# A change to a kernel

A Trainium2 kernel in Tile for eight cores. Each change is traced through the code before it is run; then its result is given, and at the end why.

## The inputs

From the reference program:

~~~python
D_MODEL = 1024
BATCH = 1
SEQ = 512
DEPTH = 2
CTX_LEN = 256
GRID_W = 64
FOURIER_WIDTH = D_MODEL // 4
N_FOURIER_HEADS = 4
FOURIER_HEAD_DIM = FOURIER_WIDTH // N_FOURIER_HEADS
V_HEAD_DIM = 64
QK_NOPE_DIM = 64
QK_ROPE_DIM = 32
QK_HEAD_DIM = QK_NOPE_DIM + QK_ROPE_DIM
N_MLA_HEADS = (D_MODEL - FOURIER_WIDTH) // V_HEAD_DIM
MLA_WIDTH = N_MLA_HEADS * V_HEAD_DIM
Q_LORA_RANK = 384
KV_LORA_RANK = 128
MIX_WIDTH = FOURIER_WIDTH + MLA_WIDTH
IN_PROJ_WIDTH = FOURIER_WIDTH + Q_LORA_RANK + KV_LORA_RANK + QK_ROPE_DIM
D_FF = 2816
CONV_WIDTH = 3
ROPE_THETA = 10000.0
NORM_EPS = 1e-6
Q_BLOCK = 128
SOFTMAX_SCALE = QK_HEAD_DIM ** -0.5
N_MOD = 6
kernel_name = "hybrid_fourier_mla_convffn_dit"
_drawn_inputs = setup_float32
def setup_float32(seed: int = 0) -> dict:
    key = jax.random.key(0)
    ks = jax.random.split(key, 24)
    f32 = jnp.float32
    def nrm(k, shape, scale):
        return jax.random.normal(k, shape, f32) * scale
    def gain(k, shape):
        return 1.0 + 0.02 * jax.random.normal(k, shape, f32)
    L, D = DEPTH, D_MODEL
    return {
        "x": jax.random.normal(ks[0], (BATCH, SEQ, D), f32),
        "c": jax.random.normal(ks[1], (BATCH, D), f32),
        "ctx": jax.random.normal(ks[2], (BATCH, CTX_LEN, D), f32),
        "c_ctx": jax.random.normal(ks[3], (D,), f32),
        "w_ada": nrm(ks[4], (L, D, N_MOD * D), 0.5 * D ** -0.5),
        "b_ada": nrm(ks[5], (L, N_MOD * D), 0.02),
        "g_mix": gain(ks[6], (L, D)),
        "w_in": nrm(ks[7], (L, D, IN_PROJ_WIDTH), D ** -0.5),
        "w_fourier": nrm(ks[8], (L, FOURIER_WIDTH, FOURIER_WIDTH), FOURIER_WIDTH ** -0.5),
        "b_fourier": nrm(ks[9], (L, FOURIER_WIDTH), 0.02),
        "g_q_a": gain(ks[10], (L, Q_LORA_RANK)),
        "w_q_b": nrm(ks[11], (L, Q_LORA_RANK, N_MLA_HEADS * QK_HEAD_DIM), Q_LORA_RANK ** -0.5),
        "g_kv_a": gain(ks[12], (L, KV_LORA_RANK)),
        "w_kv_b": nrm(ks[13], (L, KV_LORA_RANK, N_MLA_HEADS * (QK_NOPE_DIM + V_HEAD_DIM)), KV_LORA_RANK ** -0.5),
        "w_out": nrm(ks[14], (L, MIX_WIDTH, D), MIX_WIDTH ** -0.5),
        "g_ffn": gain(ks[15], (L, D)),
        "w_up": nrm(ks[16], (L, D, 2 * D_FF), D ** -0.5),
        "w_dw": nrm(ks[17], (L, CONV_WIDTH, 2 * D_FF), CONV_WIDTH ** -0.5),
        "b_dw": nrm(ks[18], (L, 2 * D_FF), 0.02),
        "w_down": nrm(ks[19], (L, D_FF, D), D_FF ** -0.5),
        "g_final": gain(ks[20], (D,)),
    }
def setup_float32(seed=0):
    import zlib
    import numpy as np
    out = dict(_drawn_inputs(seed))
    spreads = {}
    factors = {'ctx': 4.223,
     'g_mix': 8.0,
     'b_fourier': 8.0,
     'g_q_a': 8.0,
     'g_kv_a': 8.0,
     'g_ffn': 6.201,
     'b_dw': 6.966,
     'g_final': 2.95}
    for name, (base, spread) in spreads.items():
        noise = np.random.default_rng([zlib.crc32(name.encode()), seed]).standard_normal(out[name].shape)
        drawn = base * np.exp(spread * noise) if base else spread * noise
        out[name] = __import__('jax').numpy.asarray(drawn.astype(out[name].dtype))
    for name, factor in factors.items():
        out[name] = (out[name] * factor).astype(out[name].dtype)
    return out
def setup_inputs():
    return {k: jnp.asarray(v).astype(jnp.bfloat16) for k, v in setup_float32(0).items()}
~~~

## The kernel

This version passes the check below.

~~~python
import numpy as np
from concourse import mybir, bass
BF = mybir.dt.bfloat16
F16 = mybir.dt.float16
F32 = mybir.dt.float32
FR = mybir.dt.float32r
ALU = mybir.AluOpType
AF = mybir.ActivationFunctionType
AX = mybir.AxisListType
R8 = ("core_a", "core_b", "hbm")
GROUPS = [list(range(8))]
SCALE = 96.0 ** -0.5
EPS = 1e-6
D = 1024
NL, NC = 64, 32
NT = NL + NC
def input_shard_spec():
    return {
        "x": (None, R8, None),
        "ctx": (None, R8, None),
        "w_ada": (None, None, R8),
        "b_ada": (None, R8),
        "w_down": (None, R8, None),
    }
def _tables():
    def dft(n):
        a = 2 * np.pi * ((np.outer(np.arange(n), np.arange(n))) % n) / n
        return np.cos(a), np.sin(a)
    cl, sl = dft(512)
    cc, sc = dft(256)
    cl, sl, cc, sc = cl / 512 ** 0.5, sl / 512 ** 0.5, cc / 16.0, sc / 16.0
    T = np.zeros((8, NT, 8, 192), np.float32)
    for pid in range(8):
        ol = slice(pid * NL, (pid + 1) * NL)
        oc = slice(pid * NC, (pid + 1) * NC)
        for r in range(8):
            rl = slice(r * NL, (r + 1) * NL)
            rc = slice(r * NC, (r + 1) * NC)
            T[pid, 0:NL, r, 0:64] = cl[rl, ol]
            T[pid, 0:NL, r, 64:128] = sl[rl, ol]
            T[pid, NL:NT, r, 128:160] = cc[rc, oc]
            T[pid, NL:NT, r, 160:192] = sc[rc, oc]
    c64, s64 = dft(64)
    BD = np.zeros((128, 2, 128), np.float32)
    for h in range(2):
        b = slice(h * 64, h * 64 + 64)
        BD[b, 0, b] = c64 / 8
        BD[b, 1, b] = -s64 / 8
    rows = np.repeat(np.arange(8), 64).astype(np.float32)
    cols = np.tile(np.arange(64), 8).astype(np.float32)
    inv = 10000.0 ** (-np.arange(8, dtype=np.float32) / 8)
    ang = np.concatenate([rows[:, None] * inv, cols[:, None] * inv], -1)
    cos, sin = np.cos(ang).T, np.sin(ang).T
    c32 = np.concatenate([cos, cos], 0)
    s32 = np.concatenate([-sin, sin], 0)
    TAB = np.zeros((8, 128, 3, NT), np.float32)
    TAB[:, :, 1, NL:] = 1.0
    for pid in range(8):
        o = slice(pid * NL, (pid + 1) * NL)
        for k in range(4):
            q = slice(k * 32, k * 32 + 32)
            TAB[pid, q, 0, 0:NL] = (c32 if k % 2 == 0 else s32)[:, o]
            TAB[pid, q, 0, NL:] = 1.0 if k % 2 == 0 else 0.0
            TAB[pid, q, 1, 0:NL] = c32[:, o]
            TAB[pid, q, 2, 0:NL] = s32[:, o]
    return T.reshape(8, NT, 8 * 192).astype(np.float16), BD.reshape(128, 256).astype(np.float16), TAB.reshape(8, 128, 3 * NT)
def kernel(tc, ins, outs):
    nc = tc.nc
    out = outs[0]
    T_np, BD_np, TAB_np = _tables()
    T_d = nc.inline_tensor(T_np, name="dft_tab")
    BD_d = nc.inline_tensor(BD_np, name="bd_tab")
    TAB_d = nc.inline_tensor(TAB_np, name="rope_tab")
    ID_d = nc.inline_tensor(np.eye(128, dtype=np.float32), name="ident_tab")
    V, S, P, PE, SY = nc.vector, nc.scalar, nc.gpsimd, nc.tensor, nc.sync
    pid = SY.partition_id()
    from contextlib import ExitStack
    with ExitStack() as es:
        wp = es.enter_context(tc.sbuf_pool(name="wp", bufs=1))
        ap = es.enter_context(tc.sbuf_pool(name="ap", bufs=1))
        db = es.enter_context(tc.sbuf_pool(name="db", bufs=2))
        pbig = es.enter_context(tc.psum_pool(name="pbig", bufs=2))
        psm = es.enter_context(tc.psum_pool(name="psm", bufs=4))
        def big():
            return pbig.tile([128, 1024], F32, name="big")
        def sm(dt=F32, n=512):
            return psm.tile([128, n], dt, name="sm")
        warm = wp.tile([128, 512], BF, name="warm")
        V.memset(warm[:], 0.0)
        dmy = wp.tile([1, 8], F32, name="dmy")
        S.activation(dmy[:], warm[0:1, 0:8], AF.Tanh)
        r2 = lambda a: a.flatten().rearrange("(a p) -> a p", p=128)
        cvec = wp.tile([28, 128], BF, name="cvec")
        vec = wp.tile([52, 128], BF, name="vec")
        S.dma_start(out=cvec[0:8, :], in_=r2(ins["c"][:, :]))
        S.dma_start(out=cvec[8:16, :], in_=ins["c_ctx"][:].rearrange("(a p) -> a p", p=128))
        ident = wp.tile([128, 128], F32, name="ident")
        S.dma_start(out=ident[:], in_=ID_d[:, :])
        S.dma_start(out=cvec[16:28, :], in_=r2(ins["b_ada"][:, :]))
        def gate(dma, prod):
            tc.add_manual_dep(dma.ins, prod.ins.name, mybir.DependencyInfo(mybir.DependencyClass.Sync, mybir.DependencyReason.DATA), reason="load after exchange")
        wada = {}
        xin = wp.tile([NT, 1024], BF, name="xin")
        win = {}
        wq = {}
        wkv = {}
        wf = [wp.tile([128, 2, 256], BF, name=f"wf{l}") for l in range(2)]
        wo = {}
        wu = {}
        wd = {}
        dwr = wp.tile([16, 352], BF, name="dwr")
        T = wp.tile([NT, 8, 192], F16, name="T")
        BD = wp.tile([128, 2, 128], F16, name="BD")
        TAB = wp.tile([128, 3, NT], F32, name="TAB")
        def ld(dst, src, g=None):
            d = SY.dma_start(out=dst, in_=src)
            if g is not None:
                gate(d, g)
        def ld_ada(l, g=None):
            wada[l] = wp.tile([128, 8, 768], BF, name="wada")
            a = ins["w_ada"][l].rearrange("(k p) n -> p k n", p=128)
            for k in range(0, 8, 2):
                ld(wada[l][:, k:k + 2, :], a[:, k:k + 2, :], g)
        def ld_win(l, g=None, ks=(0, 2, 4, 6)):
            if 0 in ks:
                win[l] = wp.tile([128, 8, 800], BF, name="win")
            a = ins["w_in"][l].rearrange("(k p) n -> p k n", p=128)
            for k in ks:
                ld(win[l][:, k:k + 2, :], a[:, k:k + 2, :], g)
        def ld_q(l, g=None):
            wq[l] = wp.tile([128, 3, 1152], BF, name="wq")
            wkv[l] = wp.tile([128, 1536], BF, name=f"wkv{l}")
            a = ins["w_q_b"][l].rearrange("(k p) n -> p k n", p=128)
            for k in range(3):
                ld(wq[l][:, k, :], a[:, k, :], g)
            ld(wkv[l][:], ins["w_kv_b"][l], g)
            ld(wf[l][:], ins["w_fourier"][l].rearrange("(k p) n -> p k n", p=128), g)
        def ld_o(l, g=None):
            wo[l] = wp.tile([128, 8, 1024], BF, name="wo")
            a = ins["w_out"][l].rearrange("(k p) n -> p k n", p=128)
            for k in range(0, 8, 2):
                ld(wo[l][:, k:k + 2, :], a[:, k:k + 2, :], g)
        def ld_ffn(l, g=None):
            wu[l] = wp.tile([128, 8, 2, 352], BF, name="wu")
            wd[l] = wp.tile([128, 3, 1024], BF, name="wd")
            a = ins["w_up"][l].rearrange("(k p) n -> p k n", p=128)
            for gv in range(2):
                for k in range(0, 8, 4):
                    ld(wu[l][:, k:k + 4, gv, :], a[:, k:k + 4, bass.ds(pid * 352 + gv * 2816, 352)], g)
            ld(wd[l][:, 0:2, :], ins["w_down"][l][0:256, :].rearrange("(k p) n -> p k n", p=128), g)
            ld(wd[l][0:96, 2, :], ins["w_down"][l][256:352, :], g)
        def ld_dw(g=None):
            for l in range(2):
                for gv in range(2):
                    ld(dwr[l * 8 + gv * 4:l * 8 + gv * 4 + 3, :], ins["w_dw"][l][:, bass.ds(pid * 352 + gv * 2816, 352)], g)
                    ld(dwr[l * 8 + gv * 4 + 3:l * 8 + gv * 4 + 4, :], ins["b_dw"][l:l + 1, bass.ds(pid * 352 + gv * 2816, 352)], g)
        ld_ada(0)
        SY.dma_start(out=xin[0:NL, :], in_=ins["x"][0])
        SY.dma_start(out=xin[NL:NT, :], in_=ins["ctx"][0])
        S.dma_start(out=vec[0:16, :], in_=r2(ins["g_mix"][:, :]))
        S.dma_start(out=vec[16:22, :], in_=r2(ins["g_q_a"][:, :]))
        S.dma_start(out=vec[22:24, :], in_=r2(ins["g_kv_a"][:, :]))
        S.dma_start(out=vec[24:40, :], in_=r2(ins["g_ffn"][:, :]))
        S.dma_start(out=vec[40:44, :], in_=r2(ins["b_fourier"][:, :]))
        S.dma_start(out=vec[44:52, :], in_=ins["g_final"][:].rearrange("(a p) -> a p", p=128))
        ld_win(0, None, (0, 2, 4))
        identb = wp.tile([128, 128], BF, name="identb")
        V.tensor_copy(identb[:], ident[:])
        identh = wp.tile([128, 128], F16, name="identh")
        V.tensor_copy(identh[:], ident[:])
        onesb = wp.tile([128, 1], BF, name="onesb")
        V.memset(onesb[:], 1.0)
        powm = wp.tile([128, 3], F32, name="powm")
        V.memset(powm[:], -0.5)
        QRl = wp.tile([128, 12, NL], FR, name="QRl")
        QRc = wp.tile([128, 12, NC], FR, name="QRc")
        P.memset(QRl[:].bitcast(F32), 0.0)
        P.memset(QRc[:].bitcast(F32), 0.0)
        WKz = [wp.tile([128, 12, 128], BF, name="WKz")] * 2
        P.memset(WKz[0][:], 0.0)
        vc_ps = sm(BF)
        PE.transpose(vc_ps[:, 0:28], cvec[:], identb[0:28, 0:28])
        vc = wp.tile([128, 80], F32, name="vc")
        V.tensor_copy(vc[:, 0:28], vc_ps[:, 0:28])
        th = wp.tile([128, 16], F32, name="th")
        S.activation(th[:], vc[:, 0:16], AF.Tanh, scale=0.5)
        sc1 = wp.tile([128, 16], F32, name="sc1")
        V.scalar_tensor_tensor(sc1[:], th[:], 1.0, vc[:, 0:16], op0=ALU.add, op1=ALU.mult)
        scT = wp.tile([128, 8, 2], F16, name="scT")
        V.tensor_scalar(scT[:].rearrange("p k j -> p j k"), sc1[:].rearrange("p (j k) -> p j k", j=2), 0.5, None, op0=ALU.mult)
        MOD = []
        def ada(l, mid=None):
            mp = sm()
            for j in range(6):
                for k in range(8):
                    PE.matmul(mp[:, j * 2:j * 2 + 2], wada[l][:, k, j * 128:(j + 1) * 128], scT[:, k, :], start=(k == 0), stop=(k == 7))
            loc = wp.tile([128, 6, 2], F32, name=f"modloc{l}")
            prod = V.tensor_tensor(loc[:], mp[:, 0:12].rearrange("p (j t) -> p j t", t=2), vc[:, 16 + 6 * l:22 + 6 * l].unsqueeze(2).broadcast_to([128, 6, 2]), op=ALU.add)
            mod = wp.tile([128, 8, 12], F32, name=f"mod{l}")
            with tc.collective(replica_groups=GROUPS, shared_outs=[mod[:]], sems=1, stream="mod") as cc:
                inc = cc.remote_dma_broadcast_einops(mod[:], loc[:].rearrange("p a b -> p (a b)"), remote_sem=cc.sems[0], repeat="R p f -> S p R f")
                cc.wait_inc(cc.sems[0], inc, acquire=[mod[:]])
            if mid is not None:
                mid()
            M = mod[:].rearrange("p r (j t) -> p (r j) t", t=2)
            G1 = wp.tile([128, 8, 2], F32, name=f"G1{l}")
            G2 = wp.tile([128, 8, 2], F32, name=f"G2{l}")
            V.scalar_tensor_tensor(G1[:], M[:, 8:16, :], 1.0, vc[:, 28 + 8 * l:36 + 8 * l].unsqueeze(2).broadcast_to([128, 8, 2]), op0=ALU.add, op1=ALU.mult)
            V.scalar_tensor_tensor(G2[:], M[:, 32:40, :], 1.0, vc[:, 52 + 8 * l:60 + 8 * l].unsqueeze(2).broadcast_to([128, 8, 2]), op0=ALU.add, op1=ALU.mult)
            if l == 0:
                ld_win(0, prod, (6,))
                ld(TAB[:], TAB_d[bass.ds(pid, 1)].rearrange("o p (a n) -> p (o a) n", a=3), prod)
                ld_q(0, prod)
                ld(BD[:], BD_d[:, :].rearrange("p (a n) -> p a n", a=2), prod)
                ld(T[:], T_d[bass.ds(pid, 1)].rearrange("o p (a n) -> p (o a) n", a=8), prod)
            MOD.append(dict(G1=G1, G2=G2, SH1=M[:, 0:8, :], GT1=M[:, 16:24, :], SH2=M[:, 24:32, :], GT2=M[:, 40:48, :]))
        xT = ap.tile([128, 8, NL], F32, name="xT")
        cT = ap.tile([128, 8, NC], F32, name="cT")
        for hf in range(2):
            xp = sm(BF)
            for k in range(4):
                PE.transpose(xp[:, k * NT:(k + 1) * NT], xin[:, (hf * 4 + k) * 128:(hf * 4 + k + 1) * 128], identb[0:NT, 0:NT])
            v = xp[:, 0:4 * NT].rearrange("p (k t) -> p k t", k=4)
            V.tensor_copy(xT[:, hf * 4:hf * 4 + 4, :], v[:, :, 0:NL])
            V.tensor_copy(cT[:, hf * 4:hf * 4 + 4, :], v[:, :, NL:NT])
        def kprep(l, g=None):
            krw = wp.tile([128, 8, 2, 4, 32], BF, name="krw")
            w3 = win[l][:]
            for ks in (slice(0, 6), slice(6, 8)) if g is None else (slice(0, 8),):
                nk = ks.stop - ks.start
                b4 = lambda v, n: v.unsqueeze(2).broadcast_to([128, nk, 4, n])
                for o, i in ((krw[:, ks, 0, :, :], b4(w3[:, ks, 768:800], 32)), (krw[:, ks, 1, :, 0:16], b4(w3[:, ks, 784:800], 16)), (krw[:, ks, 1, :, 16:32], b4(w3[:, ks, 768:784], 16))):
                    c = V.tensor_copy(o, i)
                    if g is not None:
                        gate(c, g)
                    elif ks.start:
                        gate(c, pre["hi"])
            return krw
        def wprep(l, krw, g):
            wqr = wp.tile([128, 3, 12, 2, 32], BF, name="wqr")
            src = wq[l][:].rearrange("p k (h e) -> p k h e", h=12)
            cp = lambda o, i: gate(V.tensor_copy(o, i), g)
            for k in range(3):
                cp(wqr[:, k, :, 0, :], src[:, k, :, 64:96])
                cp(wqr[:, k, :, 1, 0:16], src[:, k, :, 80:96])
                cp(wqr[:, k, :, 1, 16:32], src[:, k, :, 64:80])
            kp = sm(BF, 1024)
            wv4 = wkv[l][:].rearrange("p (h e) -> p h e", h=12)
            wkc = wp.tile([128, 6, 128], BF, name="wkc")
            cp(wkc[:].rearrange("p c (a e) -> p (c a) e", a=2), wv4[:, :, 0:64])
            for c in range(6):
                PE.transpose(kp[:, c * 128:(c + 1) * 128], wkc[:, c, :], identb[:])
            wqn = wp.tile([128, 3, 768], BF, name="wqn")
            for k in range(3):
                gate(V.tensor_copy(wqn[:, k, :].rearrange("p (h e) -> p h e", h=12), src[:, k, :, 0:64]), g)
            kv_ = kp[:, 0:768].rearrange("p (c n) -> p c n", c=6)
            z = WKz[l][:].rearrange("p (c two) n -> p c two n", two=2)
            V.tensor_copy(z[0:64, :, 0, :], kv_[0:64])
            V.tensor_copy(z[64:128, :, 1, :], kv_[64:128])
            M12 = wp.tile([128, 2, 2, 256], F16, name="M12")
            for cs in range(2):
                m_ps = sm()
                for k in range(2):
                    PE.matmul(m_ps[:, k * 256:(k + 1) * 256], BD[:, cs, :], wf[l][:, k, :], start=True, stop=True)
                S.copy(M12[:, cs, :, :], m_ps[:].rearrange("p (k n) -> p k n", k=2))
            return dict(wqn=wqn, wqr=wqr, krw=krw, M12=M12, wv=wv4)
        dw = wp.tile([128, 3, 16], F32, name="dw")
        def dwprep():
            d_ps = sm(BF)
            for k, w in ((0, 128), (1, 128), (2, 96)):
                PE.transpose(d_ps[0:w, k * 16:(k + 1) * 16], dwr[:, k * 128:k * 128 + w], identb[0:16, 0:16])
            dv = d_ps[:, 0:48].rearrange("p (k n) -> p k n", k=3)
            V.tensor_copy(dw[:, 0:2, :], dv[:, 0:2, :])
            V.tensor_copy(dw[0:96, 2, :], dv[0:96, 2, :])
            for l in range(2):
                V.tensor_scalar(dw[:, 0:2, l * 8 + 4:l * 8 + 8], dw[:, 0:2, l * 8 + 4:l * 8 + 8], 0.5, None, op0=ALU.mult)
                V.tensor_scalar(dw[0:96, 2, l * 8 + 4:l * 8 + 8], dw[0:96, 2, l * 8 + 4:l * 8 + 8], 0.5, None, op0=ALU.mult)
        def heat(n, g):
            w_ = sm()
            for _ in range(n):
                gate(PE.matmul(w_[:, :], warm[:, 0:128], warm[:], start=True, stop=True), g)
        def rms(parts, first=None, hot=False):
            st = sm()
            o = 0
            for xt, n in parts:
                for hf in range(2):
                    sq = ap.tile([128, 4, n], BF, name=f"sq{n}{hf}")
                    S.activation(sq[:], xt[:, hf * 4:hf * 4 + 4, :], AF.Square)
                    for k in range(4):
                        i_ = PE.matmul(st[o:o + n, 0:1], sq[:, k, :], onesb[:], start=(hf + k == 0), stop=(hf * 4 + k == 7))
                        if first is not None and hf + k == 0:
                            gate(i_, pre[first])
                o += n
            if hot:
                heat(4, i_)
            ms = ap.tile([o, 2], F32, name=f"ms{o}")
            prod = V.tensor_scalar(ms[:, 0:1], st[0:o, 0:1], 1.0 / D, EPS, op0=ALU.mult, op1=ALU.add)
            P.tensor_tensor(ms[:, 1:2], ms[:, 0:1], powm[0:o, 0:1], op=ALU.pow)
            rb = sm()
            i_ = PE.matmul(rb[:, 0:o], ms[:, 1:2].broadcast_to([o, 128]), ident[0:o, 0:o], start=True, stop=True)
            if hot:
                heat(6, i_)
            return rb[:, 0:o], prod
        def xg_tile(n):
            return ap.tile([128, 8, NC], F32, name="xgc") if n == NC else ap.tile([128, 8, NT], F32, name="xg")[:, :, 0:n]
        HALVES = (slice(0, 4), slice(4, 8))
        col = lambda v, ks, t, n: v[:, ks, t].unsqueeze(2).broadcast_to([128, 4, n])
        row = lambda v, n: v.unsqueeze(1).broadcast_to([128, 4, n])
        def gained(xt, n, G, t, first=None, hot=False):
            xg = xg_tile(n)
            for ks in HALVES:
                V.tensor_tensor(xg[:, ks, :], xt[:, ks, :], col(G, ks, t, n), op=ALU.mult)
            rs, prod = rms([(xt, n)], first, hot)
            return xg, rs, prod
        KVL, KVC, FIN = {}, {}, {}
        def hilo(n):
            return [ap.tile([128, 8, NC], F16, name=nm + "c") if n == NC else ap.tile([128, 8, NT], F16, name=nm)[:, :, 0:n] for nm in ("hhi", "hlo")]
        def h_first():
            M = MOD[0]
            xg = pre["xg"]
            hi, lo = hilo(NT)
            for k in range(4, 8):
                for o, n, t in ((0, NL, 0), (NL, NC, 1)):
                    S.activation(xg[:, k, o:o + n], xg[:, k, o:o + n], AF.Identity, scale=M["G1"][:, k, t:t + 1], bias=M["SH1"][:, k, t:t + 1])
            ks = HALVES[0]
            for o, n, t in ((0, NL, 0), (NL, NC, 1)):
                v = xg[:, ks, o:o + n]
                V.tensor_tensor(v, v, col(M["G1"], ks, t, n), op=ALU.mult)
                V.tensor_tensor(v, v, col(M["SH1"], ks, t, n), op=ALU.add)
            for ks in HALVES:
                pre.setdefault("hi", V.tensor_copy(hi[:, ks, :], xg[:, ks, :]))
                prod = V.tensor_tensor(lo[:, ks, :], xg[:, ks, :], hi[:, ks, :], op=ALU.subtract)
            return (hi, lo), prod
        def h_split(l, xt, n, t):
            M = MOD[l]
            hi, lo = hilo(n)
            xg, rs, _ = gained(xt, n, M["G1"], t, None, n == NL)
            for ks in HALVES:
                v = xg[:, ks, :]
                V.tensor_tensor(v, v, row(rs, n), op=ALU.mult)
                V.tensor_tensor(v, v, col(M["SH1"], ks, t, n), op=ALU.add)
                S.copy(hi[:, ks, :], v)
            for ks in HALVES:
                prod = V.tensor_tensor(lo[:, ks, :], xg[:, ks, :], hi[:, ks, :], op=ALU.subtract)
            return (hi, lo), prod
        def proj(dst, wsl, hl, after=None):
            for i, hh in enumerate(hl):
                for k in range(8):
                    i_ = PE.matmul(dst, wsl(k), hh[:, k, :], start=(i == 0 and k == 0), stop=(i == 1 and k == 7))
                    if after is not None and i + k == 0:
                        gate(i_, after)
        def keys(l, W, hl, n, o, tag, outs_, after=None):
            kvp = sm()
            proj(kvp[:, 0:n], lambda k: win[l][:, k, 640:768], hl, after)
            sqk = ap.tile([128, n], BF, name="sqk" + tag)
            S.activation(sqk[:], kvp[:, 0:n], AF.Square)
            rp = sm()
            for j in range(2):
                proj(rp[:, j * n:(1 + j) * n], lambda k: W["krw"][:, k, j, :, :].rearrange("p a b -> p (a b)"), hl)
            st = sm()
            PE.matmul(st[0:n, 0:1], sqk[:], onesb[:], start=True, stop=True)
            ms = ap.tile([n, 2], F32, name="msk" + tag)
            V.tensor_scalar(ms[:, 0:1], st[0:n, 0:1], 1.0 / 128, EPS, op0=ALU.mult, op1=ALU.add)
            P.tensor_tensor(ms[:, 1:2], ms[:, 0:1], powm[0:n, 0:1], op=ALU.pow)
            PE.matmul(st[:, 128:128 + n], ms[:, 1:2].broadcast_to([n, 128]), ident[0:n, 0:n], start=True, stop=True)
            ck = ap.tile([128, n], F32, name="ck" + tag)
            S.activation(ck[:], kvp[:, 0:n], AF.Copy, scale=vc[:, 50 + l:51 + l])
            ta = ap.tile([128, n], F32, name="ta" + tag)
            tb = ap.tile([128, n], F32, name="tb" + tag)
            V.tensor_tensor(ta[:], rp[:, 0:n], TAB[:, 1, o:o + n], op=ALU.mult)
            V.tensor_tensor(tb[:], rp[:, n:2 * n], TAB[:, 2, o:o + n], op=ALU.mult)
            send = []
            b = 0
            for dst, tg, w in outs_:
                kvl = ap.tile([128, 2, w], FR, name="kvl" + tg)
                V.tensor_tensor(kvl[:, 1, :], ta[:, b:b + w], tb[:, b:b + w], op=ALU.add)
                prod = V.tensor_tensor(kvl[:, 0, :], ck[:, b:b + w], st[:, 128 + b:128 + b + w], op=ALU.mult)
                K_ = ap.tile([128, 2, 8, w], FR, name="KV" + tg)
                send.append((kvl, K_))
                dst[l] = K_
                b += w
            return [(kvl[:], K_[:], "R p a t -> S p a R t") for kvl, K_ in send]
        def exchange(send):
            with tc.collective(replica_groups=GROUPS, shared_outs=[d for _, d, _ in send], sems=len(send), stream="kvc" if len(send) == 1 else "kv") as cc:
                incs = [cc.remote_dma_broadcast_einops(d, a, remote_sem=cc.sems[i], repeat=pat) for i, (a, d, pat) in enumerate(send)]
                for i, (a, d, pat) in enumerate(send):
                    cc.wait_inc(cc.sems[i], incs[i], acquire=[d])
        def four_in(l, hl, kk):
            fin_loc = ap.tile([NT, 256], F16, name="finloc")
            fp = sm()
            for k in range(8):
                PE.matmul(fp[0:kk, 0:256], hl[0][:, k, :], win[l][:, k, 0:256], start=(k == 0), stop=(k == 7))
            S.copy(fin_loc[0:kk, :], fp[0:kk, 0:256])
            FIN[l] = ap.tile([NT, 8, 256], F16, name="FIN")
            return [(fin_loc[0:kk], FIN[l][0:kk], "R p f -> S p R f")]
        def queries(l, W, hl, n, parts):
            cqp = sm()
            for c in range(3):
                proj(cqp[:, c * n:(c + 1) * n], lambda k: win[l][:, k, 256 + c * 128:384 + c * 128], hl)
            c3 = cqp[:, 0:3 * n].rearrange("p (c t) -> p c t", c=3)
            cq = ap.tile([128, 3, n], F16, name="cq")
            prod = V.tensor_tensor(cq[:], c3, vc[:, 44 + 3 * l:47 + 3 * l].unsqueeze(2).broadcast_to([128, 3, n]), op=ALU.mult)
            st = sm()
            rqs = []
            for i, (tag, QR, o, w, per) in enumerate(parts):
                sq_ = ap.tile([128, 3, per, w], BF, name="sqq" + tag)
                S.activation(sq_[:], c3[:, :, o:o + w].unsqueeze(2).broadcast_to([128, 3, per, w]), AF.Square)
                rows = per * w
                for c in range(3):
                    PE.matmul(st[0:rows, i:i + 1], sq_[:, c, :, :].rearrange("p a t -> p (a t)"), onesb[:], start=(c == 0), stop=(c == 2))
                ms = ap.tile([128, 2], F32, name="msq" + tag)
                V.tensor_scalar(ms[0:rows, 0:1], st[0:rows, i:i + 1], 1.0 / (384 * SCALE * SCALE), EPS / (SCALE * SCALE), op0=ALU.mult, op1=ALU.add)
                P.tensor_tensor(ms[0:rows, 1:2], ms[0:rows, 0:1], powm[0:rows, 0:1], op=ALU.pow)
                rqs.append(ms)
            qn = ap.tile([128, 6, n], F16, name="qn")
            for hf in range(2):
                qp = sm()
                for i in range(3):
                    g = hf * 3 + i
                    for k in range(3):
                        PE.matmul(qp[:, i * n:(i + 1) * n], W["wqn"][:, k, g * 128:(g + 1) * 128], cq[:, k, :], start=(k == 0), stop=(k == 2))
                S.copy(qn[:, hf * 3:hf * 3 + 3, :], qp[:, 0:3 * n].rearrange("p (c t) -> p c t", c=3))
            for hf in range(2):
                qp = sm()
                for i in range(3):
                    g = hf * 3 + i
                    for k in range(3):
                        PE.matmul(qp[:, i * n:(i + 1) * n], W["wqr"][:, k, 2 * g:2 * g + 2, :, :].rearrange("p h a b -> p (h a b)"), cq[:, k, :], start=(k == 0), stop=(k == 2))
                q3 = qp[:, 0:3 * n].rearrange("p (c t) -> p c t", c=3)
                for tag, QR, o, w, per in parts:
                    qz = QR[:].rearrange("p (c two) t -> p c two t", two=2)
                    for b in range(2):
                        sl = slice(b * 64, b * 64 + 64)
                        V.tensor_tensor(qz[sl, hf * 3:hf * 3 + 3, b, :], q3[sl, :, o:o + w], TAB[sl, 0, o:o + w].unsqueeze(1).broadcast_to([64, 3, w]), op=ALU.mult)
            QA = [ap.tile([128, 12, w], FR, name="QA" + tag) for tag, QR, o, w, per in parts]
            for g in range(3):
                qp = sm()
                for i in range(4):
                    h = g * 4 + i
                    PE.matmul(qp[:, i * n:(i + 1) * n], WKz[l][:, h, :], qn[:, h // 2, :], start=True, stop=True)
                v = qp[:, 0:4 * n].rearrange("p (c t) -> p c t", c=4)
                for qa, (tag, QR, o, w, per) in zip(QA, parts):
                    (S.copy if tag == "l" else V.tensor_copy)(qa[:, g * 4:g * 4 + 4, :], v[:, :, o:o + w])
            return [(qa, p[1], ms) for qa, p, ms in zip(QA, parts, rqs)], prod
        def kv_tok(l):
            kt = ap.tile([128, 6, 128], F16, name="kt")
            kl = KVL[l][:, 0, :, :].bitcast(F32).rearrange("p r t -> p (r t)")
            kc = KVC[l][:, 0, :, :].bitcast(F32).rearrange("p r t -> p (r t)")
            for b0, nb, src in ((0, 4, kl), (4, 2, kc)):
                tp = sm()
                for i in range(nb):
                    PE.transpose(tp[:, i * 128:(i + 1) * 128], src[:, i * 128:(i + 1) * 128], ident[:])
                S.copy(kt[:, b0:b0 + nb, :], tp[:, 0:128 * nb].rearrange("p (b n) -> p b n", n=128))
            return kt
        def attend(l, Q, kt, lat):
            QA, QR, rsq = Q
            n = NL if lat else NC
            per = 2 if lat else 3
            rows = per * n
            o = 0 if lat else NL
            OT = ap.tile([128, 12, n], F16, name="OT" + ("l" if lat else "c"))
            col = 1
            nk = 768 if lat else 256
            ntile = 12 // per
            for t in range(ntile):
                s = big()
                hs = slice(t * per, t * per + per)
                q = QA[:, hs, :].rearrange("p h t -> p (h t)")
                qr = QR[:, hs, :].rearrange("p h t -> p (h t)")
                if lat:
                    PE.matmul(s[0:rows, 0:512], q, KVL[l][:, 0, :, :], start=True, stop=False)
                    PE.matmul(s[0:rows, 0:512], qr, KVL[l][:, 1, :, :], start=False, stop=True)
                    c0 = 512
                else:
                    c0 = 0
                PE.matmul(s[0:rows, c0:c0 + 256], q, KVC[l][:, 0, :, :], start=True, stop=False)
                PE.matmul(s[0:rows, c0:c0 + 256], qr, KVC[l][:, 1, :, :], start=False, stop=True)
                mx = db.tile([128, 1], F32, name="mx")
                V.reduce_max(mx[0:rows, :], s[0:rows, 0:nk], axis=AX.X)
                nm = db.tile([128, 1], F32, name="nm")
                V.tensor_scalar(nm[0:rows, :], mx[0:rows, :], rsq[0:rows, col:col + 1], -1.0, op0=ALU.mult, op1=ALU.mult)
                Pt = db.tile([128, 768], F16, name="Pt")
                sums = db.tile([128, 1], F32, name="sums")
                S.activation(Pt[0:rows, 0:nk], s[0:rows, 0:nk], AF.Exp, bias=nm[0:rows, :], scale=rsq[0:rows, col:col + 1], accum_out=sums[0:rows, :])
                rc = db.tile([128, 1], F32, name="rc")
                V.reciprocal(rc[0:rows, :], sums[0:rows, :])
                dg = db.tile([128, 128], F16, name="dg")
                V.tensor_scalar(dg[0:rows, 0:rows], identh[0:rows, 0:rows], rc[0:rows, :], None, op0=ALU.mult)
                nb = nk // 128
                PT = db.tile([128, 768], F16, name="PT")
                hb = 3 if lat else 2
                for b0 in range(0, nb, hb):
                    tp = sm()
                    for b in range(hb):
                        PE.matmul(tp[:, b * rows:(b + 1) * rows], Pt[0:rows, (b0 + b) * 128:(b0 + b + 1) * 128], dg[0:rows, 0:rows], start=True, stop=True)
                    (V.tensor_copy if (b0 == 0 and (lat or t % 2)) else S.copy)(PT[:, b0 * rows:(b0 + hb) * rows], tp[:, 0:hb * rows])
                op = sm()
                for b in range(nb):
                    PE.matmul(op[:, 0:rows], kt[:, b if lat else b + 4, :], PT[:, b * rows:(b + 1) * rows], start=(b == 0), stop=(b == nb - 1))
                ov = op[:, 0:rows].rearrange("p (h t) -> p h t", h=per)
                if t % 2 == 0:
                    S.copy(OT[:, hs, :], ov)
                else:
                    V.tensor_copy(OT[:, hs, :], ov)
            return OT
        def mix_out(l, W, OT, AB, lat, xt, first=None):
            n = NL if lat else NC
            tag = "l" if lat else "c"
            mix = ap.tile([128, 8, n], F16, name="mix" + tag)
            fo = sm()
            a0, b0 = (0, 64) if lat else (128, 160)
            for m in range(2):
                i = 0
                for cs, c0 in ((0, a0), (1, b0)):
                    for k in range(2):
                        PE.matmul(fo[:, m * n:(m + 1) * n], W["M12"][:, cs, k, m * 128:(m + 1) * 128], AB[:, k, c0:c0 + n], start=(i == 0), stop=(i == 3))
                        i += 1
                S.activation(mix[:, m, :], fo[:, m * n:(m + 1) * n], AF.Identity, bias=vc[:, 68 + 2 * l + m:69 + 2 * l + m])
            for hf in range(2):
                vp = sm()
                for i in range(6):
                    h = hf * 6 + i
                    b = (h % 2) * 64
                    PE.matmul(vp[b:b + 64, (i // 2) * n:(i // 2 + 1) * n], W["wv"][:, h, 64:128], OT[:, h, :], start=True, stop=True)
                (V.tensor_copy if hf == 0 else S.copy)(mix[:, 2 + hf * 3:5 + hf * 3, :], vp[:, 0:3 * n].rearrange("p (c t) -> p c t", c=3))
            gt = MOD[l]["GT1"]
            for hf in range(4):
                yp = sm()
                for mm in range(2):
                    m = hf * 2 + mm
                    for k in range(8):
                        i_ = PE.matmul(yp[:, mm * n:(mm + 1) * n], wo[l][:, k, m * 128:(m + 1) * 128], mix[:, k, :], start=(k == 0), stop=(k == 7))
                        if first is not None and hf + mm + k == 0:
                            gate(i_, pre[first])
                for mm in range(2):
                    m = hf * 2 + mm
                    V.scalar_tensor_tensor(xt[:, m, :], yp[:, mm * n:(mm + 1) * n], gt[:, m, (0 if lat else 1):(1 if lat else 2)], xt[:, m, :], op0=ALU.mult, op1=ALU.add)
        def fourier(l):
            AB = ap.tile([128, 2, 192], F16, name="AB")
            w = 192 if l == 0 else 128
            kk = NT if l == 0 else NL
            ps = sm()
            for m in range(2):
                for r in range(8):
                    PE.matmul(ps[:, m * w:(m + 1) * w], FIN[l][0:kk, r, m * 128:(m + 1) * 128], T[0:kk, r, 0:w], start=(r == 0), stop=(r == 7))
            V.tensor_copy(AB[:, :, 0:w], ps[:, 0:2 * w].rearrange("p (m n) -> p m n", m=2))
            return AB
        def gather_h(l, xt, lat, first=None):
            n = NL if lat else NC
            tag = "l" if lat else "c"
            M = MOD[l]
            t = 0 if lat else 1
            xg, rs, st_ = gained(xt, n, M["G2"], t, first)
            h2 = []
            for hf, ks in enumerate(HALVES):
                h_ = ap.tile([128, 4, n], F16, name=f"h2{tag}{hf}")
                V.tensor_tensor(xg[:, ks, :], xg[:, ks, :], row(rs, n), op=ALU.mult)
                prod = V.tensor_tensor(h_[:], xg[:, ks, :], col(M["SH2"], ks, t, n), op=ALU.add)
                h2.append(h_)
            H = [ap.tile([128, 8, 4, n], F16, name=f"H{tag}{h}") for h in range(2)]
            with tc.collective(replica_groups=GROUPS, shared_outs=[h_[:] for h_ in H], sems=2, stream="h" + tag) as cc:
                for h in range(2):
                    inc = cc.remote_dma_broadcast_einops(H[h][:].rearrange("p r k t -> p r (k t)"), h2[h][:].rearrange("p k t -> p (k t)"), remote_sem=cc.sems[h], repeat="R p f -> S p R f")
                for h in range(2):
                    cc.wait_inc(cc.sems[h], inc, acquire=[H[h][:]])
            if l == 1:
                heat(16, st_)
            return H, prod
        def up(l, H, lat, g):
            n = NL if lat else NC
            N = 8 * n
            for c, w in ((0, 128), (1, 128), (2, 96)):
                ts = []
                for gv in range(2):
                    u = (sm() if lat else big())[0:w, 0:N]
                    for k in range(8):
                        i_ = PE.matmul(u, wu[l][:, k, gv, c * 128:c * 128 + w], H[k // 4][:, :, k % 4, :], start=(k == 0), stop=(k == 7))
                        pre.setdefault(("up", l, lat), i_)
                    pr = lambda i: dw[0:w, c, l * 8 + gv * 4 + i:l * 8 + gv * 4 + i + 1]
                    t_ = db.tile([128, 512], F32, name=f"cv{gv}")
                    o_ = db.tile([128, 512], F16, name=f"co{gv}")
                    S.activation(t_[0:w, 0:N], u, AF.Identity, bias=pr(3), scale=pr(1))
                    V.scalar_tensor_tensor(t_[0:w, 1:N], u[:, 0:N - 1], pr(0), t_[0:w, 1:N], op0=ALU.mult, op1=ALU.add)
                    V.scalar_tensor_tensor(o_[0:w, 0:N - 1], u[:, 1:N], pr(2), t_[0:w, 0:N - 1], op0=ALU.mult, op1=ALU.add)
                    V.tensor_copy(o_[0:w, N - 1:N], t_[0:w, N - 1:N])
                    ts.append(o_)
                th_ = db.tile([128, 512], F16, name="thg")
                S.activation(th_[0:w, 0:N], ts[0][0:w, 0:N], AF.Tanh, scale=0.5)
                V.tensor_scalar(th_[0:w, 0:N], th_[0:w, 0:N], 1.0, None, op0=ALU.add)
                V.tensor_tensor(th_[0:w, 0:N], th_[0:w, 0:N], ts[0][0:w, 0:N], op=ALU.mult)
                V.tensor_tensor(g[0:w, c, :], th_[0:w, 0:N], ts[1][0:w, 0:N], op=ALU.mult)
                yield c
        def down(l, g, lat, xt, between=None):
            n = NL if lat else NC
            N = 8 * n
            tag = "l" if lat else "c"
            gt = MOD[l]["GT2"]
            tt = 0 if lat else 1
            nh = 4 if lat else 2
            per = 8 // nh
            CH = ((0, 128), (1, 128), (2, 96))
            dps = {}
            def part(m, cs):
                for c, w in cs:
                    i_ = PE.matmul(dps[m], wd[l][0:w, c, m * 128:(m + 1) * 128], g[0:w, c, :], start=(c == 0), stop=(c == 2))
                return i_
            def alloc(m):
                if lat:
                    dps[m] = (big() if m in (0, 3, 6) else sm())[:, 0:N]
                elif m % 2 == 0:
                    one = sm()
                    dps[m], dps[m + 1] = one[:, 0:N], one[:, N:2 * N]
            if lat:
                for m in range(4):
                    alloc(m)
                    part(m, CH[0:2])
            after = between() if between is not None else None
            snd = [ap.tile([128, 8 * 2 * NL], F16, name=f"snd{h}")[:].rearrange("p (r k t) -> p r k t", r=8, k=per) for h in range(nh)]
            rcv = [ap.tile([128, 8, per, n], F16, name=f"rcvl{h}" if lat else f"Hc{h}") for h in range(nh)]
            with tc.collective(replica_groups=GROUPS, shared_outs=[r_[:] for r_ in rcv], sems=nh, stream="d" + tag) as cc:
                for h in range(nh):
                    for pair in range(per // 2):
                        m0 = h * per + pair * 2
                        for m in (m0, m0 + 1):
                            if m not in dps:
                                alloc(m)
                        for m in (m0, m0 + 1):
                            i_ = part(m, CH[2:] if lat and m < 4 else CH)
                            if after is not None and m == 0:
                                gate(i_, after)
                        for e in range(2):
                            prod = (V.tensor_copy if e else S.copy)(snd[h][:, :, pair * 2 + e, :], dps[m0 + e].rearrange("p (r t) -> p r t", r=8))
                    inc = cc.remote_dma_broadcast_einops(rcv[h][:].rearrange("p r k t -> p r (k t)"), snd[h][:].rearrange("p r k t -> p r (k t)"), remote_sem=cc.sems[h], rearrange="R p S f -> S p R f")
                for h in range(nh):
                    cc.wait_inc(cc.sems[h], inc, acquire=[rcv[h][:]])
            if l == 1:
                heat(10, prod)
            def finish(hs=range(nh)):
                for h in hs:
                    ps = sm()
                    for r in range(8):
                        i_ = PE.matmul(ps[:, 0:per * n], identh[:], rcv[h][:, r, :, :], start=(r == 0), stop=(r == 7))
                    for mm in range(per):
                        m = h * per + mm
                        V.scalar_tensor_tensor(xt[:, m, :], ps[:, mm * n:(mm + 1) * n], gt[:, m, tt:tt + 1], xt[:, m, :], op0=ALU.mult, op1=ALU.add)
                return i_
            return finish
        pre = {}
        def early():
            vc2_ps = sm(BF)
            PE.transpose(vc2_ps[:, 0:52], vec[:, :], identb[0:52, 0:52])
            V.tensor_copy(vc[:, 28:80], vc2_ps[:, 0:52])
            rs, _ = rms([(xT, NL), (cT, NC)])
            pre["xg"] = xg = xg_tile(NT)
            for xt, o, n in ((xT, 0, NL), (cT, NL, NC)):
                p_ = V.tensor_tensor(xg[:, :, o:o + n], xt[:], rs[:, o:o + n].unsqueeze(1).broadcast_to([128, 8, n]), op=ALU.mult)
            heat(7, p_)
        ada(0, early)
        hl_, prod = h_first()
        krw = kprep(0)
        W = dict(krw=krw)
        exchange(keys(0, W, hl_, NT, 0, "a", [(KVL, "l", NL), (KVC, "c", NC)]) + four_in(0, hl_, NT))
        W = wprep(0, krw, prod)
        (Ql, Qc), prod = queries(0, W, hl_, NT, [("l", QRl, 0, NL, 2), ("c", QRc, NL, NC, 3)])
        ld_o(0, prod)
        ld_ffn(0, prod)
        ld_dw(prod)
        ld_ada(1)
        ld_win(1)
        ld_q(1)
        kt = kv_tok(0)
        OTl = attend(0, Ql, kt, True)
        dwprep()
        AB = fourier(0)
        mix_out(0, W, OTl, AB, True, xT)
        Hl, prod = gather_h(0, xT, True)
        ada(1)
        OTc = attend(0, Qc, kt, False)
        mix_out(0, W, OTc, AB, False, cT)
        W = wprep(1, kprep(1, prod), prod)
        gl = ap.tile([128, 3, 512], F16, name="gl")
        gc = ap.tile([128, 3, 256], F16, name="gc")
        ul = up(0, Hl, True, gl)
        next(ul)
        Hc, prod = gather_h(0, cT, False, ("up", 0, True))
        ld_o(1, prod)
        next(ul)
        for _ in up(0, Hc, False, gc):
            pass
        fin_c = down(0, gc, False, cT)
        next(ul)
        keep = []
        def between():
            i_ = fin_c()
            keep.append(h_split(1, cT, NC, 1)[0])
            return i_
        fin_l = down(0, gl, True, xT, between)
        i_ = fin_l((0, 1, 2))
        exchange(keys(1, W, keep[0], NC, NL, "c", [(KVC, "c", NC)], i_))
        fin_l((3,))
        hl_, _ = h_split(1, xT, NL, 0)
        exchange(keys(1, W, hl_, NL, 0, "l", [(KVL, "l", NL)]) + four_in(1, hl_, NL))
        (Ql,), prod = queries(1, W, hl_, NL, [("l", QRl, 0, NL, 2)])
        ld_ffn(1, prod)
        kt = kv_tok(1)
        OTl = attend(1, Ql, kt, True)
        AB = fourier(1)
        mix_out(1, W, OTl, AB, True, xT)
        Hl, _ = gather_h(1, xT, True)
        for _ in up(1, Hl, True, gl):
            pass
        down(1, gl, True, xT)()
        xg = xg_tile(NL)
        st = sm()
        yp = big()
        for hf, ks in enumerate(HALVES):
            sq = ap.tile([128, 4, NL], BF, name=f"sq{NL}{hf}")
            S.activation(sq[:], xT[:, ks, :], AF.Square)
            V.tensor_tensor(xg[:, ks, :], xT[:, ks, :], vc[:, 72 + 4 * hf:76 + 4 * hf].unsqueeze(2).broadcast_to([128, 4, NL]), op=ALU.mult)
            for k in range(4):
                PE.matmul(st[0:NL, 0:1], sq[:, k, :], onesb[:], start=(hf + k == 0), stop=(hf * 4 + k == 7))
        ms = ap.tile([NL, 2], F32, name="ms64")
        V.tensor_scalar(ms[:, 0:1], st[0:NL, 0:1], 1.0 / D, EPS, op0=ALU.mult, op1=ALU.add)
        P.tensor_tensor(ms[:, 1:2], ms[:, 0:1], powm[0:NL, 0:1], op=ALU.pow)
        for m in range(8):
            PE.transpose(yp[0:NL, m * 128:(m + 1) * 128], xg[:, m, :], ident[:])
        NY = 4
        cy = 1024 // NY
        y = [ap.tile([NL, cy], BF, name=f"y{h}") for h in range(NY)]
        for h in range(NY):
            if h % 2 == 0:
                V.tensor_scalar(y[h][:], yp[0:NL, h * cy:(h + 1) * cy], ms[:, 1:2], None, op0=ALU.mult)
            else:
                S.activation(y[h][:], yp[0:NL, h * cy:(h + 1) * cy], AF.Copy, scale=ms[:, 1:2])
        Y = [wp.tile([NL, 8, cy], BF, name=nm) for nm in ("wo", "win", "wq", "wada")]
        with tc.collective(replica_groups=GROUPS, shared_outs=[v[:] for v in Y], sems=NY, stream="mod") as cc:
            for h in range(NY):
                inc = cc.remote_dma_broadcast_einops(Y[h][:], y[h][:], remote_sem=cc.sems[h], repeat="R p f -> S p R f")
            for h in range(NY):
                cc.wait_inc(cc.sems[h], inc, acquire=[Y[h][:]])
        o3 = out[0].rearrange("(r p) f -> p r f", r=8)
        for h in range(NY):
            (SY if h % 2 == 0 else S).dma_start(out=o3[:, :, h * cy:(h + 1) * cy], in_=Y[h][:])
~~~

## The check

Each version is built for the chip and then run in the instruction-level simulator with its race detector on. The run must end, and the outputs must be finite and agree with the reference within bounds. A version can fail by a data race, a semaphore race, a deadlock, NaN or inf, wrong values, a read of memory that it has not written, or a refusal by the build. The simulator fills memory that was never written with NaN and refuses most reads of bytes that still belong to an earlier tile. Tile gives a tile its slot at its first write; tiles of one tag take their slots in the order in which the code first writes them, while other ready work may be reordered; a deadlock over slots is found when the kernel is built.

## Change 1, to the kernel above

~~~diff
--- before.py
+++ after.py
@@ -684,22 +684,19 @@
         next(ul)
         Hc, prod = gather_h(0, cT, False, ("up", 0, True))
         ld_o(1, prod)
+        uc = up(0, Hc, False, gc)
+        next(uc)
+        next(uc)
         next(ul)
-        for _ in up(0, Hc, False, gc):
-            pass
+        next(uc)
+        fin_l = down(0, gl, True, xT)
         fin_c = down(0, gc, False, cT)
-        next(ul)
-        keep = []
-        def between():
-            i_ = fin_c()
-            keep.append(h_split(1, cT, NC, 1)[0])
-            return i_
-        fin_l = down(0, gl, True, xT, between)
-        i_ = fin_l((0, 1, 2))
-        exchange(keys(1, W, keep[0], NC, NL, "c", [(KVC, "c", NC)], i_))
-        fin_l((3,))
+        fin_l()
         hl_, _ = h_split(1, xT, NL, 0)
         exchange(keys(1, W, hl_, NL, 0, "l", [(KVL, "l", NL)]) + four_in(1, hl_, NL))
+        fin_c()
+        hc_, _ = h_split(1, cT, NC, 1)
+        exchange(keys(1, W, hc_, NC, NL, "c", [(KVC, "c", NC)]))
         (Ql,), prod = queries(1, W, hl_, NL, [("l", QRl, 0, NL, 2)])
         ld_ffn(1, prod)
         kt = kv_tok(1)
~~~

### Trace

1. The diff, in order.
 - `ld_o(1, prod)` is now followed by `uc = up(0, Hc, False, gc)` and two `next(uc)`. This touches PSUM tag `big`, `db` tags `cv0/cv1/co0/co1/thg`, and `gc[:, 0:2, :]`.
 - A context `next(ul)` stays; the `for _ in up(0, Hc, False, gc)` loop goes and a third `next(uc)` replaces it.
 - `fin_l = down(0, gl, True, xT)` now precedes `fin_c = down(0, gc, False, cT)`, without `between`. This touches tags `snd0..3`, `rcvl0..3`, `Hc0/Hc1`, and streams "dl" and "dc".
 - The later `next(ul)` is removed.
 - `between` and `keep` are removed. `fin_l()` runs over all four parts, and the latent exchange (stream "kv") comes before `fin_c()`, the context `h_split` and the context exchange (stream "kvc").

2. Context generator. `up` loops over c = 0, 1, 2, and the work for a chunk stands before its `yield c`. Trip 1 of `uc` writes `gc[0:128, 0, :]`, trip 2 writes `gc[0:128, 1, :]`, trip 3 writes `gc[0:96, 2, :]`. Three `next(uc)` calls therefore fill everything that `wd[l][0:w, c, ...]` pairs with in `down(0, gc, ...)`. The generator stays suspended at its last yield, and nothing follows that yield, so nothing of `gc` is lost.

3. Latent generator. Is `ul` also advanced three times? In the earlier code the calls were: one after `ul = up(0, Hl, True, gl)`, one after `ld_o(1, prod)`, one after `fin_c = down(0, gc, False, cT)`. The hunk opens with the first as context and keeps the second as context. The third is the line `-        next(ul)`, and none of the added lines names `ul`. The count after the change is two.
 - Call 1: c = 0, w = 128, writes `gl[0:128, 0, :]` by `V.tensor_tensor(g[0:w, c, :], ...)`.
 - Call 2: c = 1, w = 128, writes `gl[0:128, 1, :]`.
 - c = 2, w = 96 is never traced in layer 0: no matmuls into `u`, no conv, no write to `gl[0:96, 2, :]`.

4. Does anything else write those bytes first? `gl = ap.tile([128, 3, 512], F16, name="gl")` is one tile of its own tag in a `bufs=1` pool, so no other tag shares its slot. There is no memset of `gl`. The other writer is `for _ in up(1, Hl, True, gl)`, which is in layer 1, after the layer 0 `down`. At byte level each partition of `gl` holds 3 × 1024 = 3072 bytes, and bytes 2048 to 3071 are unwritten when layer 0 reads them.

5. Who reads them? In `down(0, gl, True, xT)`, `alloc(m)` and `part(m, CH[0:2])` run for m = 0..3 and read chunks 0 and 1 only, both written. Then `after` is None. In the collective, h = 0, per = 2, m = 0: `part(0, CH[2:])` issues `PE.matmul(dps[m], wd[l][0:96, 2, 0:128], g[0:96, 2, :], start=False, stop=True)`. Its moving operand is exactly the unwritten region. Trips m = 1, 2, 3 do the same, and m = 4..7 do so through the full `CH`. No schedule supplies a writer, since none exists before it in program order. Tile tracks dependencies on accesses that were traced; an absent producer gives no edge. The read is certain on every core. The simulator has NaN in those bytes, so the sums in `dps`, then `snd`, `rcvl`, and `xT` would also be NaN.

6. Could the build stop sooner through slots? PSUM in `down` latent: m = 0 `big`, 1 and 2 `sm`, 3 `big`; that is two of two `big` and two of four `sm`. The `big` tiles of `uc` are all consumed by its conv lines, traced earlier. For h = 0 the `S.copy` and `V.tensor_copy` into `snd[0]` free m = 0 and 1; h = 1 frees m = 2 and 3; m = 4, 5, 7 take `sm`, m = 6 takes a freed `big`. With `between` gone, fewer `sm` tiles compete. No cycle shows.

7. Tags shared by the two `down` calls. `snd0` and `snd1` are taken by the latent call first, then by context; the context copies wait for the latent sends out of them, which depend on nothing in the context call. `Hc0/Hc1` hold the gathered context until the last matmul of `uc`, traced before `fin_c = down(...)`. Their new holders are released by `fin_c()`, and no later tile before that takes those tags.

8. The moved exchanges. `keys(1, W, hl_, NL, 0, "l", ...)` uses `kvll` and `KVl`, while the context call uses `kvlc` and `KVc`. `h_split(1, cT, ...)` uses `hhic`, `hloc`, `xgc`, so `hl_` in `hhi/hlo` survives until `queries`. `KVC[1]` is set before `kv_tok(1)` reads it. The former `after` gates only ordered work; `cT` still has its `fin_c()` update traced before the split. These places hold.

9. Operand legality. The added lines call existing helpers with shapes already in use, so no new operand form reaches an engine.

10. Weighing. The reordering itself closes, but the lost third `next(ul)` leaves `gl[0:96, 2, :]` without a writer before `part(0, CH[2:])`. That fault is met on every schedule. NaN in the output would be its consequence; the read of never-written bytes comes earlier. The forecast is a failure by a read of unwritten memory, with NaN as the nearest alternative label.

Verdict before the run: it reads memory that it has not written, or goes out of bounds (chance of passing: 2 in 100).

### Result

The version read memory that it had not written, or went out of bounds.

~~~text
concourse.bass_interp.WorkerFailure: Worker process crashed during simulation: 1 (exit code 1), 2 (exit code 1), 3 (exit code 1), 4 (exit code 1), 5 (exit code 1), 6 (exit code 1), 7 (exit code 1), 8 (exit code 1)
Worker 1 raised RuntimeError: Attempt to read data for sbuf tensor gl_1321 (id: 172) accessed memory that's uninitialized
(The other workers' errors are in this exception's `raised`, and on stderr.)
~~~

## Trying a fix

Step 5 found this fault, on the count from step 3. Worker 1's "gl_1321 (id: 172)" is the single `gl` tile, whose bytes 2048 to 3071 on partitions 0 to 95 have no layer 0 writer. A third `next(ul)` before `down(0, gl, True, xT)` supplies it.

~~~diff
--- before.py
+++ after.py
@@ -690,4 +690,5 @@
         next(ul)
         next(uc)
+        next(ul)
         fin_l = down(0, gl, True, xT)
         fin_c = down(0, gc, False, cT)
~~~

Both generators now advance three times, so `gl[0:96, 2, :]` is written before `part(0, CH[2:])`. `Hl` still holds its gathered data, and the added chunk takes `sm` tiles that its conv lines release before `down` needs them. The NaN path closes too. What remains is a race or slot cycle in the new order of streams "dl", "dc", "kv" and "kvc", which the crash hid; the shared `snd0` and `snd1` wait only for earlier sends, so passing is likelier. Chance of passing: 80 in 100.

The patched version passed the check.

The run confirms that the third `next(ul)` closes the read of unwritten memory, and that the new order of the streams passes the check; the patched version was not run on a chip. The patch cures the fault: it restores a missing producer and gives up no part of the change. By the code, another place should do: next to the kept `next(ul)`, before the third `next(uc)`. No run tested that place.

## Why change 1 failed

The deciding rule comes from the code: `up` is a generator, and chunk c is traced only by the `next` that reaches its `yield c`. Before the change the call after `fin_c = down(0, gc, False, cT)` protected the latent `down`: it traced the last chunk first.

The result on a chip would be harmed too (not run). By the code, stale SBUF bytes would be multiplied by `wd`, summed through `rcvl` and added into `xT`.

The trace in hindsight. The forecast was right. Step 3 decided it, and step 5 followed the gap to its reader. The unwritten bytes lie on all 128 partitions, of which `down` reads 96. The latent `down` takes `big` for m = 0, 3, 6 and `sm` for 1, 2, 4, 5, 7, as step 6 states.

The trace named no second fault, and none showed. The slot question of step 6 was settled by the build, which finds slot deadlocks and let this version reach the simulator. So the crash could hide a race but not a slot cycle, as the try has it; a slot cycle made by the added chunk would have stopped the build of the patched version. The doubts of steps 7 and 8, on data through shared tags and moved exchanges, could not be settled by this crash. The patched version keeps the same reordering and passes the check, which settles them for the simulator only.

To carry over. When a change moves, removes or unrolls calls on a generator that fills a buffer chunk by chunk, count the `next` calls per generator before each reader of that buffer, and compare with the chunks that this reader reads.
